# A change to a kernel

A Trainium2 kernel in raw Bass. Each change is traced through the code before it is run; then its result is given, and at the end why.

## The inputs

From the reference program:

~~~python
D_MODEL = 1024
BATCH = 1
SEQ = 512
DEPTH = 2
DEC_BATCH = 8
DEC_SEQ = 1
PAST_LEN = 2048
PAGE_SIZE = 128
N_META = 16
N_HEADS = 8
HEAD_DIM = 64
N_KV_HEADS = 4
GROUP = N_HEADS // N_KV_HEADS
ROT_DIM = HEAD_DIM // 4
ROPE_THETA = 500000.0
ATT_W = N_HEADS * HEAD_DIM
KV_W = N_KV_HEADS * HEAD_DIM
N_IDX_HEADS = 8
IDX_DIM = 64
IDX_ROT_DIM = IDX_DIM // 4
IDX_W_SCALE = (N_IDX_HEADS * IDX_DIM) ** -0.5
TOPK_MAX = 256
QBLOCK = 128
N_REC_HEADS = 4
REC_KEY_DIM = 128
REC_VAL_DIM = 128
REC_W = N_REC_HEADS * REC_KEY_DIM
REC_V = N_REC_HEADS * REC_VAL_DIM
REC_CHUNK = 64
D_FF = -(-8 * D_MODEL // (3 * 256)) * 256
EPS = 1e-6
SPLIT_SIZES = (ATT_W, KV_W, KV_W, N_IDX_HEADS * IDX_DIM, IDX_DIM, N_IDX_HEADS,
               REC_W, REC_W, REC_V, REC_V, D_MODEL, D_MODEL)
D_IN = sum(SPLIT_SIZES)
kernel_name = "meta_dsa_hgrn2_gated_hybrid_step"
_drawn_inputs = setup_inputs
def setup_inputs(seed: int = 0) -> dict:
    key = jax.random.key(seed)
    ks = jax.random.split(key, 24)
    f32 = jnp.float32
    n_pages = PAST_LEN // PAGE_SIZE
    n_pool = (DEC_BATCH * n_pages * 5) // 4
    def nrm(k, shape, scale):
        return jax.random.normal(k, shape, f32) * scale
    def gain(k, shape):
        return 1.0 + 0.01 * jax.random.normal(k, shape, f32)
    page_table = jax.random.permutation(ks[7], n_pool)[:DEC_BATCH * n_pages].reshape(DEC_BATCH, n_pages).astype(jnp.int32)
    return {
        "x_prompt": nrm(ks[0], (BATCH, SEQ, D_MODEL), 1.0),
        "x_sample": nrm(ks[1], (DEC_BATCH, DEC_SEQ, D_MODEL), 1.0),
        "cache_k": nrm(ks[2], (DEPTH, n_pool, PAGE_SIZE, N_KV_HEADS, HEAD_DIM), 1.0),
        "cache_v": nrm(ks[3], (DEPTH, n_pool, PAGE_SIZE, N_KV_HEADS, HEAD_DIM), 1.0),
        "cache_idx_k": nrm(ks[4], (DEPTH, n_pool, PAGE_SIZE, IDX_DIM), 1.0),
        "state_rec": nrm(ks[5], (DEPTH, DEC_BATCH, N_REC_HEADS, REC_KEY_DIM, REC_VAL_DIM), 0.5),
        "page_table": page_table,
        "meta_tokens": nrm(ks[6], (N_META, D_MODEL), 1.0),
        "w_in": nrm(ks[8], (DEPTH, D_MODEL, D_IN), D_MODEL ** -0.5),
        "norm_mix": gain(ks[9], (DEPTH, D_MODEL)),
        "q_norm": gain(ks[10], (DEPTH, HEAD_DIM)),
        "k_norm": gain(ks[11], (DEPTH, HEAD_DIM)),
        "lb_raw": nrm(ks[12], (DEPTH, REC_W), 0.1),
        "rec_norm": gain(ks[13], (DEPTH, REC_VAL_DIM)),
        "w_pa": nrm(ks[14], (DEPTH, ATT_W, D_MODEL), ATT_W ** -0.5),
        "w_pb": nrm(ks[15], (DEPTH, REC_V, D_MODEL), REC_V ** -0.5),
        "w_o": nrm(ks[16], (DEPTH, D_MODEL, D_MODEL), D_MODEL ** -0.5),
        "norm_ffn": gain(ks[17], (DEPTH, D_MODEL)),
        "w_gu": nrm(ks[18], (DEPTH, D_MODEL, 2 * D_FF), D_MODEL ** -0.5),
        "w_down": nrm(ks[19], (DEPTH, D_FF, D_MODEL), D_FF ** -0.5),
    }
def setup_inputs(seed=0):
    import zlib
    import numpy as np
    out = dict(_drawn_inputs(seed))
    spreads = {}
    factors = {'norm_mix': 4.014, 'q_norm': 8.0, 'k_norm': 5.218, 'rec_norm': 8.0, 'norm_ffn': 4.936}
    for name, (base, spread) in spreads.items():
        noise = np.random.default_rng([zlib.crc32(name.encode()), seed]).standard_normal(out[name].shape)
        drawn = base * np.exp(spread * noise) if base else spread * noise
        out[name] = __import__('jax').numpy.asarray(drawn.astype(out[name].dtype))
    for name, factor in factors.items():
        out[name] = (out[name] * factor).astype(out[name].dtype)
    return out
~~~

## The kernel

This version passes the check below. Parts that the changes do not touch are left out, as marked.

~~~python
def constants():
    import numpy as np
    P, T, TP = 128, 536, 528
    parts, where, at = [], {}, 0
    def add(name, a):
        nonlocal at
        full = np.zeros((P, a.shape[1]), np.float32)
        full[: a.shape[0]] = a
        where[name] = (at, a.shape[0], a.shape[1])
        parts.append(full)
        at += a.shape[1]
    i = np.arange(P)
# ... lines 13 to 49 left out
        half = 64 >> lev
# ... lines 51 to 54 left out
def build(nc, t, out):
# ... lines 56 to 61 left out
    P = 128
    DEPTH, DM, DFF = 2, 1024, 2816
    NP, NB = 512, 8
    META = 16
    TP = NP + META
    T = TP + NB
    HT = T // 2
    KT = DM // P
# ... lines 70 to 74 left out
    TILES = [(128 * j, min(128, TP - 128 * j)) for j in range(5)]
# ... lines 76 to 80 left out
    A_TILES = [12, 8, 9, 10, 11, 4, 5, 0, 1, 2, 3, 6, 7]
    UA, UB, UC, UP, UO = 0, 16, 32, 48, 64
# ... lines 83 to 110 left out
    BLOCKS = 17
# ... lines 112 to 114 left out
    for c in range(5):
        rec += [("decayed", c), ("rec_out", c), ("state", c)]
# ... lines 117 to 119 left out
    TAILS = [7, 3, 4, 5, 6]
    BLK = [(0, 0), (0, 1), (0, 2), (0, 4), (0, 3)] + [(n2, j) for n2 in range(1, 4) for j in range(4)]
# ... lines 122 to 134 stand in the diff
                 16: [("rec_out", 1)], 17: [("rec_out", 2)], 18: [("rec_out", 3)], 19: [("rec_out", 4)]}
# ... lines 136 to 143 stand in the diff
                 10: [("tail", 3), ("scores", 3, 1), ("diff", 5, 1)], 11: [("tail", 4), ("scores", 4, 1), ("diff", 6, 1)],
                 13: [("tail", 5), ("scores", 5, 1)],
                 14: [("tail", 6), ("scores", 6, 1), ("decayed_queries", 0), ("decayed_queries", 1)]}
    DVE_BEHIND = {0: [("scan", 0)], 1: [("scan", 2), ("diagonal", 0)], 2: [("diff", 0, 1), ("diagonal", 1)],
                  3: [("product", 0, 0), ("product", 0, 1)], 4: [("diff", 2, 0), ("scores", 0, 0)],
                  5: [("product", 1, 0), ("product", 1, 1)], 6: [("product", 2, 0), ("product", 2, 1), ("scores", 1, 0)],
                  7: [("diff", 4, 0), ("scores", 2, 0)], 8: [("product", 3, 0), ("product", 3, 1)],
                  9: [("product", 4, 0), ("product", 4, 1), ("scores", 3, 0)], 10: [("diff", 6, 0), ("scores", 4, 0)],
# ... lines 152 to 159 stand in the diff
        items.append("none")
    ITEM = {name: n for n, name in enumerate(items)}
# ... lines 162 to 164 left out
    with ctx:
        def sb(name, shape, dt=f32):
            return ctx.enter_context(nc.sbuf_tensor(name, shape, dt))
        def sem(name):
            return ctx.enter_context(nc.semaphore(name))
# ... lines 170 to 178 left out
        eps = sb("eps", [P, 1])
        state = sb("state", [P, 4, P])
# ... lines 181 to 216 left out
        row_st = sb("row_st", [P, 2, 4])
# ... lines 218 to 229 left out
        TB = T * 4
        A = place("proj_att", [P, 13, T], 0)
        PB0 = 29248
        B = place("proj_rec", [P, 16, T], PB0)
# ... lines 234 to 257 left out
        E = place("E", [P, 2, TP], o_ss)
        pT = place("pT", [P, 2, 5, P], o_ss + 2 * TP * 4)
        sel_turned = [place("sel_turned", [P, 512], o_ss)[:, :], state[:, :, :].rearrange("p a b -> p (a b)")]
        sq = place("sq", [P, 2, T], o_v)
        std = place("std", [P, T], o_v + 2 * TB)
        tmp = place("tmp", [P, 2, T], o_v + 3 * TB)
# ... lines 264 to 271 left out
        K = place_n("K", [P, 4, T], KT * TB + 16 * TP)
        X = [X0, X1, X2]
        s0 = place_n("s0", [P, 2, NB, P], 0)
        gate_out = place("gate_out", [P, 2, T], o_ss + 2 * TB)
        att_hl = place("att_hl", [P, 2, 4, T], o_tok, f32r)
# ... lines 277 to 279 left out
        decayed = place("decayed", [P, 2, 512], 6 * TB + 5 * 2048)
        Asc = place("Asc", [P, 4, 512], o_v)
        v_blk = place("v_blk", [NB, NB, P], o_v + 8192)
        k_s = place("k_s", [NB, 512], o_v + 12288)
# ... lines 284 to 294 left out
        acc = [ctx.enter_context(nc.psum_tensor(f"acc{i}", [P, 2, 512], f32)) for i in range(2)]
        work = [ctx.enter_context(nc.psum_tensor(f"work{i}", [P, 1024], f32)) for i in range(2)]
# ... lines 297 to 304 left out
        def C(name, rows=None):
            at, r, c = where[name]
# ... lines 307 to 316 left out
        turn_drained = [sem(f"turn_drained{i}") for i in range(2)]
        rec_filled = [sem(f"rec_filled{i}") for i in range(2)]
        rec_drained = [sem(f"rec_drained{i}") for i in range(2)]
        S = {n: sem(n) for n in (
            "vector_order scalar_order gpsimd_order loads_ready x_landed x_ready par_ready squares squares_used "
            "normed_hi normed_lo square_sum rec_acted gate_acted silu_done up_scaled qk_squares qk_normed roped dup_landed ki_dup_landed rope_landed "
            "page_rows_ready pages_gathered0 pages_gathered1 index_done dots_done topk bounds_exp x_turned "
            "weights_ready count_ready count_done list_part mask_counts slots_ready flag_ready "
# ... lines 325 to 331 stand in the diff
        def wait(eng, name, L, per, n):
            eng.wait_ge(S[name], L * per + n)
        def hold(eng):
            eng.sem_inc(S["held"], 1)
# ... lines 336 to 340 left out
        def wait_drained(eng, L, item):
            eng.wait_ge(drained[ITEM[item] % 2], L * (ITEMS // 2) + ITEM[item] // 2 + 2)
        def rec_full(n):
            return rec[n][0] in ("diagonal", "level")
        def rec_tile(name):
            n = REC[name]
            return work[1][:, :] if rec_full(n) else work[1][:, 512 * (n % 2):512 * (n % 2) + 512]
        def wait_rec_filled(eng, L, name):
            eng.wait_ge(rec_filled[REC[name] % 2], L * REC_ODD[REC[name] % 2] + REC[name] // 2 + 1)
            return rec_tile(name)
        def wait_rec_drained(eng, L, name):
# ... lines 352 to 362 stand in the diff
            def __init__(self, eng, s, L, per):
                self.eng, self.s, self.L, self.per, self.n = eng, s, L, per, 0
# ... lines 365 to 371 left out
        VEC, SCA = t["steps"]
# ... lines 373 to 376 left out
        def store_state(sync, L, h):
            wait(sync, "s0_ready", L, 32, 8 * h + 8)
            sync.dma_start(out[9][ds(L, 1), :, h, :, :].rearrange("l b k v -> k (l b) v"), s0[:, h % 2, :, :])\
                .then_inc(S["s0_stored"], 16)
        def relu_buf(m, n, w):
            return relu[0:n, m % 2, 0:w]
        block = ctx.enter_context(nc.Block())
# ... lines 384 to 624 left out
        def _(pe):
            ident = C("ident")
            def transpose(dst, src):
                k = src.shape[0]
                return pe.transpose(dst, src, ident[0:k, 0:k])
# ... lines 630 to 638 left out
            for L in range(DEPTH):
# ... lines 640 to 672 left out
                def rope_item(n):
# ... lines 674 to 676 left out
                    else:
                        at = A_TILES.index(n)
# ... lines 679 to 814 left out
                def slots(r):
                    ps = begin(("slots", r))
                    for m in range(4):
                        half, b = r // 2, 4 * (r % 2) + m
                        at = (m // 2) * 512 + (m % 2) * 137
# ... lines 820 to 869 left out
                def v_turn(c):
# ... lines 871 to 875 left out
                def sel_swap():
# ... lines 877 to 891 left out
                def qk(block):
                    n2, j = BLK[block]
                    r0, n = TILES[j]
                    for s in range(2):
                        pe.wait_ge(qk_drained[s], L * BLOCKS + block + 1)
                    hold(pe)
                    for c in range(0, WIDTH[j], 512):
                        w = min(512, WIDTH[j] - c)
                        for m in range(4) if j == 4 else [n2]:
                            for s in range(2):
                                p0 = 64 * s
                                key = A[p0:p0 + 64, 4 + m // 2, :] if 64 * (m % 2) == p0 else k_dup[p0:p0 + 64, m // 2, :]
                                query = A[p0:p0 + 64, m, r0:r0 + n]
                                if j == 4:
                                    query = A[p0:p0 + 64, :, :].rearrange("p a t -> p (a t)")[:, m * T + r0:m * T + r0 + 32]
                                out_rows = acc[s][32 * m:32 * m + 32, c // 512, 0:w] if j == 4 else acc[s][0:n, c // 512, 0:w]
                                mm = pe.matmul(out_rows, query, key[:, c:c + w], start=True, stop=True)
                                if c + w == WIDTH[j] and (j < 4 or m == 3):
# ... lines 910 to 916 stand in the diff
                    wait(pe, "probs", L, 2 * BLOCKS, 2 * block + s + 1)
# ... lines 918 to 928 stand in the diff
                    n, ps = TILES[j][1], pv_tile()
                    for s in range(2):
                        pe.wait_ge(turn_drained[s], L * BLOCKS + block + 1)
                    hold(pe)
                    for m in range(4) if j == 4 else [n2]:
                        at = m * n if j == 4 else 0
# ... lines 935 to 942 stand in the diff
                def rec_begin(name):
# ... lines 944 to 951 left out
                def sample_turn(name):
                    ps = rec_begin(name)
                    if name == "k_sample":
                        wait(pe, "keys", L, 4, 4)
# ... lines 956 to 973 left out
                def level(lev, hp):
                    ps, at = rec_begin(("level", lev, hp)), X[lev % 3]
# ... lines 976 to 981 left out
                def level_tail(lev):
# ... lines 983 to 985 left out
                    left, right = (K, B) if lev == 7 else (X[lev % 3], X[lev % 3])
                    for h in range(4):
                        mm = pe.matmul(tail_tile[:, h * 16:h * 16 + 16], left[:, h, 512:528], right[:, h, 512:528],
                                       start=True, stop=True)
                    mm.then_inc(S["tail_filled"], 1)
                def rank1(h):
                    if h == 0:
                        wait_rec_drained(pe, L, "k_sample")
# ... lines 994 to 1003 stand in the diff
                    for b in range(NB):
                        mm = pe.matmul(sample_tile(h)[:, b:b + 1], s0[:, h % 2, b, :], B[:, h, TP + b:TP + b + 1],
                                       start=True, stop=True)
                    return mm
                def late_sample(h):
                    wait(pe, "pv_drained", L, BLOCKS, BLOCKS)
                    rec_sample(h).then_inc(S["sample_filled"], 1)
# ... lines 1011 to 1029 left out
                def chunk_state(c):
                    n = TILES[c][1]
                    ps = rec_begin(("state", c))
                    wait_rec_drained(pe, L, ("decayed", c))
# ... lines 1034 to 1037 left out
                rec_step = {"v_turn": late_v_turn, "diagonal": diagonal, "level": level, "level_tail": level_tail,
                            "rank1": rank1, "rec_sample": late_sample, "decayed": chunk_decayed, "rec_out": chunk_out, "state": chunk_state}
                def rec_steps(steps):
                    for step in steps:
                        if isinstance(step, tuple):
                            rec_step[step[0]](*step[1:])
                        else:
# ... lines 1045 to 1058 stand in the diff
                    rec_steps(PE_AMID.get(block, ()))
# ... lines 1060 to 1070 stand in the diff
                hold(pe)
# ... lines 1072 to 1088 stand in the diff
                    for half in range(2):
# ... lines 1090 to 1096 stand in the diff
                hold(pe)
                for n in range(KT, 2 * KT):
                    unit(UP + n, n % 2, 4, rec_hl, 0, n % 2, OP // 2 + n // 2)
                wait(pe, "merged_hi", L, 8, 8)
                wait(pe, "merged_lo", L, 8, 8)
# ... lines 1102 to 1131 left out
        def _(act):
# ... lines 1133 to 1152 left out
            for L in range(DEPTH):
                so = Order(act, S["scalar_order"], L, SCA)
# ... lines 1155 to 1159 left out
                def split(u, slot, q, kt=KT):
                    act.wait_ge(raw_ready[slot], L * (UNITS // 4 * 16) + q * 16 + 16)
                    act.wait_ge(unit_done, L * UNITS + u + 1)
                    act.activation(w_hi[slot % 2][:, 0:kt, :], raw[slot][:, 0:kt, :], ACT.Copy).then_inc(hi_done, 1)
# ... lines 1164 to 1173 left out
                def qk_square(m):
                    at = A_TILES.index(order[m])
# ... lines 1176 to 1272 left out
                def behind(n):
# ... lines 1274 to 1281 left out
                    if n == 21:
                        for h in range(4):
                            wait(act, "forget", L, 4, h + 1)
                            act.activation(log_f[:, h, :], B[:, 4 + h, 0:TP], ACT.Ln).then_inc(S["log_forget"], 1)
# ... lines 1286 to 1294 left out
                for n in range(16):
                    split(UC + n + 2, (n + 2) % 4, (UC + n + 2) // 4, KT if n < 14 else 4)
                    act.wait_ge(taken[n % 2], L * (OUTS // 2) + (OC + n) // 2 + 2)
                    hold(act)
# ... lines 1299 to 1304 stand in the diff
                def rec_drain(dst, name, src=None):
                    ps = wait_rec_filled(act, L, name)
                    act.activation(dst, ps if src is None else src(ps), ACT.Copy).then_inc(rec_drained[REC[name] % 2], 1)
                def att_drain(block):
                    n2, j = BLK[block]
                    r0, n = TILES[j]
                    wait(act, "pv_filled", L, BLOCKS, block + 1)
                    if block in SAMPLE_OF:
                        act.activation(B[:, 8 + SAMPLE_OF[block], TP:T], sample_tile(SAMPLE_OF[block]), ACT.Copy)\
                            .then_inc(S["sample_drained"], 1)
                    if j == 4:
                        act.activation(A[:, 0:4, r0:r0 + n], pv_tile()[:, 0:4 * n].rearrange("p (m t) -> p m t", t=n), ACT.Copy)\
                            .then_inc(S["pv_drained"], 1)
                    else:
                        act.activation(A[:, n2, r0:r0 + n], pv_tile()[:, 0:n], ACT.Copy).then_inc(S["pv_drained"], 1)
# ... lines 1320 to 1324 left out
                def level_exp(lev, half):
                    hs, w = HALVES[lev], (512 if HALVES[lev] >= 16 else TP)
                    wait(act, "lev_diff", L, 14, 2 * lev + half + 1)
                    at = X[lev % 3][:, :, 0:w].rearrange("p h (b c) -> p h b c", c=2 * hs)
                    at = at[:, :, :, 0:hs] if half else at[:, :, :, hs:]
# ... lines 1330 to 1342 left out
                def query_exp():
                    wait_rec_filled(act, L, ("level", 5, 1))
                    wait(act, "tail_filled", L, 5, TAILS.index(5) + 1)
                    act.activation(X2[:, :, :], B[:, 4:8, 0:TP], ACT.Exp).then_inc(S["decay_last"], 1)
                def decayed_drain(c):
                    n = TILES[c][1]
                    rec_drain(decayed[0:n, c % 2, :], ("decayed", c), lambda ps: ps[0:n, :])
                def sample_drain(h):
                    wait(act, "sample_filled", L, 2, h - 1)
                    act.activation(B[:, 8 + h, TP:T], sample_tile(h), ACT.Copy).then_inc(S["sample_drained"], 1)
                def out_drain(c):
                    r0, n = TILES[c]
                    rec_drain(B[:, 8:12, r0:r0 + n], ("rec_out", c),
                              lambda ps: ps.rearrange("p (h t) -> p h t", t=P)[:, :, 0:n])
                rec_step = {"exp": level_exp, "key_exp": key_exp, "v_turn": late_v_drain, "decayed": decayed_drain,
                            "rec_out": out_drain, "rec_sample": sample_drain}
                def rec_steps(steps):
                    for step in steps:
                        if isinstance(step, tuple):
                            rec_step[step[0]](*step[1:])
                        elif step == "last_decay":
# ... lines 1364 to 1371 stand in the diff
                        act.wait_ge(qk_drained[s], L * BLOCKS + block + 2)
                        act.activation(E[:, s, 0:w], E[:, s, 0:w], ACT.Exp, bias=row_st[:, s, 0:1],
                                       scale=-1.0, accum_out=row_st[:, s, 2:3]).then_inc(S["exps"], 1)
                def att_probs(block):
                    j, w = BLK[block][1], WIDTH[BLK[block][1]]
                    for s in range(2):
                        wait(act, "recips", L, BLOCKS, block + 1)
                        act.activation(E[:, s, 0:w], E[:, s, 0:w], ACT.Copy, scale=row_st[:, s, 3:4])\
                            .then_inc(S["probs"], 1)
                    for s in range(2):
                        act.wait_ge(turn_filled[s], L * BLOCKS + block + 1)
                        ps = turn_tile_of(s)
                        if j < 4:
# ... lines 1385 to 1392 stand in the diff
                    if 0 < block <= BLOCKS:
                        att_drain(block - 1)
                    rec_steps(ACT_AHEAD.get(block, ()))
# ... lines 1396 to 1428 stand in the diff
                act.wait_ge(S["s0_stored"], L * 64 + 64)
                hold(act)
                for k in range(KT):
                    split_merge(k + 10)
                    wait(act, "mixed", L, 8, k + 1)
                    act.activation(merged[:, 0, k, :], mix[:, k % 2, :], ACT.Copy).then_inc(S["merged_hi"], 1)
# ... lines 1435 to 1477 left out
        def _(vec):
# ... lines 1479 to 1532 left out
            for L in range(DEPTH):
# ... lines 1534 to 1681 left out
                def next_part():
                    part, n = rest_parts.pop(0)
                    part(n)
# ... lines 1685 to 1839 left out
                def sel_swap():
# ... lines 1841 to 1845 left out
                            vec.tensor_copy(A[64 * side:64 * side + 64, s:4:2, TP:T], src).then_inc(S["att_ready"], 1)
# ... lines 1847 to 1890 left out
                for n in range(10, 24):
# ... lines 1892 to 1895 left out
                        done += 1
                    if 14 <= n - 1 <= 17:
# ... lines 1898 to 1906 stand in the diff
                        TS(K[:, h, :], B[:, 4 + h, :], -1.0, 1.0, ALU.mult, ALU.add).then_inc(S["keys"], 1)
                    vec.wait_ge(S["state_stored"], L * 16 + 16)
                    vec.memset(state[:, :, :], 0.0).then_inc(S["state_cleared"], 1)
                def scan(h):
                    if h == 0:
                        wait(vec, "keys", L, 4, 4)
# ... lines 1913 to 1960 left out
                def decayed_keys(hp):
                    at = slice(2 * hp, 2 * hp + 2)
# ... lines 1963 to 1965 left out
                def decayed_queries(hp):
                    at = slice(2 * hp, 2 * hp + 2)
# ... lines 1968 to 1970 left out
                    TT(B[:, at, 0:TP], X2[:, at, :], B[:, at, 0:TP], ALU.mult).then_inc(S["q_decayed"], 1)
                def make_v_blk(h):
                    if h == 0:
                        wait_rec_drained(vec, L, "v_sample")
                    TT(v_blk[:, :, :], v_s[:, h * P:(h + 1) * P].unsqueeze(1).broadcast_to((NB, NB, P)),
                       C("ident")[0:8, 0:8].unsqueeze(2).broadcast_to((NB, NB, P)), ALU.mult)\
                        .then_inc(S["v_blk_ready"], 1)
                def state_step(c):
                    ps = wait_rec_filled(vec, L, ("state", c))
                    if c == 0:
                        wait(vec, "state_cleared", L, 1, 1)
                    for h in range(4):
                        if c:
                            wait(vec, "state_ready", L, 20, 4 * c - 3 + h)
                        STT(state[:, h, :], state[:, h, :], last_decay[:, h, c:c + 1], ps[:, h * P:(h + 1) * P],
                            ALU.mult, ALU.add).then_inc(S["state_ready"], 1)
                    vec.drain().then_inc(rec_drained[REC[("state", c)] % 2], 1)
                def sample_state(c):
# ... lines 1989 to 2003 stand in the diff
                            rec_step[step[0]](*step[1:])
                        else:
                            rec_once[step]()
                def att_scores(block):
# ... lines 2008 to 2012 left out
                    for s in range(2):
                        vec.wait_ge(qk_filled[s], L * BLOCKS + block + 1)
                        ps = acc[s][:, :, :].rearrange("p a b -> p (a b)")
                        if block:
                            vec.wait_ge(turn_filled[s], L * BLOCKS + block)
                        hold(vec)
                        vec.tensor_tensor_reduce(E[:, s, 0:w], ps[:, 0:w], mask, -ATT_SCALE, 3e38,
                                                 ALU.add, ALU.min, row_st[:, s, 0:1]).then_inc(qk_drained[s], 1)
                for block in range(STEPS):
                    if block < BLOCKS:
                        att_scores(block)
                    rec_steps(DVE_AHEAD.get(block, ()))
                    if block < BLOCKS:
# ... lines 2026 to 2064 stand in the diff
                    wait(vec, "merged_hi", L, 8, k + 1)
                    TT(merged[:, 1, k, :], mix[:, k % 2, :], merged[:, 0, k, :].bitcast(f32), ALU.subtract)\
                        .then_inc(S["merged_lo"], 1)
                for k in range(KT):
                    wait_unit(vec, L, UP + KT + k)
                    if k >= 2:
                        wait(vec, "merged_lo", L, 8, k - 1)
                    take(TT(halves(mix[:, k % 2, :]), acc[k % 2][:, :, 0:HT], halves(gate_in(1, k)), ALU.mult), k)
                    vec.wait_ge(taken[k % 2], L * (OUTS // 2) + OP // 2 + KT // 2 + k // 2 + 2)
                    TT(mix[:, k % 2, :], mix[:, k % 2, :], att_part(k), ALU.add).then_inc(S["mixed"], 1)
# ... lines 2075 to 2080 left out
                def x_update(k, i):
                    TT(halves(x[:, k, :]), acc[i][:, :, 0:HT], halves(x[:, k, :]), ALU.add).then_inc(taken[i], 1)
# ... lines 2083 to 2092 left out
                for part in range(2):
# ... lines 2094 to 2110 left out
                    if part == 0:
                        with vec.Fori(0, 4) as g:
                            for i in range(2):
                                wait_unit(vec, L, UD[part] + g * 4 + 2 * i + 1)
                                xk = x[:, ds(g * 2 + i, 1), :].rearrange("p a (b c) -> p (a b) c", b=2)
                                TT(xk, acc[i][:, :, 0:HT], xk, ALU.add).then_inc(taken[i], 1)
# ... lines 2117 to 2122 left out
                if ITEM.get("none") is not None:
                    wait_filled(vec, L, "none")
# ... lines 2125 to 2131 stand in the diff
         (2, 8, 1, 256), (2, 8, 1, 256), (2, 8, 1, 64), (2, 8, 4, 128, 128)]
_SHAPES = [(1, 512, 1024), (8, 1, 1024), (2, 1, 528, 4, 64), (2, 1, 528, 4, 64), (2, 1, 528, 64), (2, 1, 4, 128, 128),
# ... lines 2134 to 2155 left out
~~~

## The check

Each version is built for the chip and then run in the instruction-level simulator with its race detector on. The run must end, and the outputs must be finite and agree with the reference within bounds. A version can fail by a data race, a semaphore race, a deadlock, NaN or inf, wrong values, a read of memory that it has not written, or a refusal by the build. The simulator fills memory that was never written with NaN and refuses most reads of bytes that still belong to an earlier tile.

## Change 1, to the kernel above

~~~diff
--- before.py
+++ after.py
@@ -122,13 +122,13 @@
     PE_AHEAD = {1: [("diagonal", 0)], 2: [("diagonal", 1)], 4: [("level", 0, 0)], 6: [("level", 1, 0)],
                 7: [("level", 2, 0)], 9: [("level", 3, 0), ("level_tail", 3)], 10: [("level", 4, 0), ("level_tail", 4)],
                 12: [("level", 5, 0), ("level_tail", 5)], 13: [("level", 6, 0), ("level_tail", 6)]}
-    PE_AMID = {0: ["v_sample", "k_sample"], 3: [("v_turn", 3), ("v_turn", 4), ("level_tail", 7)], 4: [("level", 0, 1)],
+    PE_AMID = {3: [("v_turn", 3), ("v_turn", 4)], 4: [("level", 0, 1)],
                6: [("level", 1, 1)], 7: [("level", 2, 1)], 9: [("level", 3, 1)], 10: [("level", 4, 1)],
                12: [("level", 5, 1)], 13: [("level", 6, 1)], 14: [("decayed", 0)], 15: [("decayed", 1)],
                16: [("decayed", 2)], 17: [("decayed", 3)], 18: [("decayed", 4)]}
-    PE_BEHIND = {14: [("rec_out", 0), ("state", 0), ("rank1", 0)], 15: [("rec_out", 1), ("state", 1), ("rank1", 1)],
+    PE_BEHIND = {3: [("level_tail", 7)], 14: [("rec_out", 0), ("state", 0), ("rank1", 0)], 15: [("rec_out", 1), ("state", 1), ("rank1", 1)],
                  16: [("rec_out", 2), ("state", 2), ("rank1", 2)], 17: [("rec_out", 3), ("state", 3)],
-                 18: [("rec_out", 4), ("state", 4)], 19: [("rec_sample", 2), ("rank1", 3), ("rec_sample", 3)]}
+                 18: [("rec_out", 4), ("state", 4)]}
     SAMPLE_OF = {15: 0, 16: 1}
     ACT_AHEAD = {3: [("exp", 0, 1)], 4: [("exp", 1, 0)], 5: [("exp", 2, 0)], 6: ["last_decay"], 8: [("exp", 4, 0)],
                  11: [("exp", 6, 0)], 12: [("key_exp", 1)], 13: [("key_exp", 4)], 15: [("rec_out", 0)],
@@ -136,8 +136,8 @@
     ACT_BEHIND = {0: ["v_sample", "k_sample"], 2: [("exp", 0, 0)], 3: [("v_turn", 3), ("v_turn", 4)], 4: [("exp", 1, 1)],
                   5: [("exp", 2, 1)], 6: [("exp", 3, 0)], 7: [("exp", 3, 1)], 8: [("exp", 4, 1)], 9: [("exp", 5, 0)],
                   10: [("exp", 5, 1)], 11: [("exp", 6, 1), ("key_exp", 0)], 12: [("key_exp", 2), ("key_exp", 3)],
-                  13: ["query_exp"], 14: [("decayed", 0)], 15: [("decayed", 1)], 16: [("decayed", 2)], 17: [("decayed", 3)],
-                  18: [("decayed", 4)], 19: [("rec_sample", 2), ("rec_sample", 3)]}
+                  13: ["query_exp"], 14: [("decayed", 0)], 15: [("decayed", 1)], 16: [("decayed", 2)], 17: [("decayed", 3), "att_hi"],
+                  18: [("decayed", 4)]}
     DVE_AHEAD = {0: ["keys"], 1: [("scan", 1)], 2: [("scan", 3), ("diff", 0, 0)], 3: [("diff", 1, 0)],
                  4: [("tail", 7), ("diff", 1, 1)], 5: [("scores", 0, 1), ("diff", 2, 1)], 6: [("diff", 3, 0)],
                  7: [("scores", 1, 1), ("diff", 3, 1)], 8: [("scores", 2, 1), ("diff", 4, 1)], 9: [("diff", 5, 0)],
@@ -152,8 +152,8 @@
                   11: [("product", 5, 0), ("product", 5, 1)], 12: [("product", 6, 0), ("product", 6, 1), ("scores", 5, 0)],
                   13: [("decayed_keys", 0), ("decayed_keys", 1), ("scores", 6, 0)], 14: [("v_blk", 0)],
                   15: [("state", 0), ("sample_state", 0), ("v_blk", 1)], 16: [("state", 1), ("sample_state", 1), ("v_blk", 2)],
-                  17: [("state", 2)], 18: [("state", 3)],
-                  19: [("state", 4), ("sample_state", 2), ("v_blk", 3), ("sample_state", 3)]}
+                  17: [("state", 2), "att_lo"],
+                  18: [("state", 3), ("sample_state", 2), ("v_blk", 3)], 19: [("state", 4)]}
     items += ["rec_sums"] + [("rec_spread", h) for h in range(4)]
     items += ["norm2"]
     if len(items) % 2:
@@ -325,7 +325,7 @@
             "masks_ready setup rows_ready k_gathered0 k_gathered1 k_gathered2 k_gathered3 v_gathered exps recips probs pv_filled pv_drained keys state_cleared tail_filled tail_drained rank_filled sample_filled sample_drained mask_final mask_copied att_hi att_lo q_sel_ready "
             "sel_scores sel_exp sel_probs_ready sel_out att_ready tok_stored "
             "forget scores_cleared log_forget decay_sum lev_diff lev_exp lev_ready q_decayed decay_last k_exp k_decayed state_ready state_stored "
-            "v_blk_ready s0_landed0 s0_landed1 s0_ready s0_stored rec_squares rec_squares_used rec_root rec_f rec_hi rec_lo mixed merged_hi merged_lo "
+            "v_blk_ready s0_landed0 s0_landed1 s0_ready s0_stored rec_squares rec_root rec_f rec_hi rec_lo mixed merged_hi merged_lo "
             "x_updated act_done hid_hi hid_lo held y_ready y_stored0 y_stored1 "
             "gate_spilled0 gate_spilled1 gate_back0 gate_back1").split()}
         NORMS = 2
@@ -352,11 +352,17 @@
             eng.wait_ge(rec_drained[REC[name] % 2], L * REC_ODD[REC[name] % 2] + REC[name] // 2 + 1)
         def turn_tile_of(s):
             return work[0][:, 512 * s:512 * s + 512]
+        def last_turn(s):
+            return acc[s][0:16, 1, 0:128]
+        def short_turned(s):
+            return pT[:, s, :, :].rearrange("p c t -> p (c t)")
         def pv_tile():
             return work[0][:, 0:128]
         tail_tile = acc[0][0:16, 1, 32:96]
-        def rank_tile(half):
-            return acc[half][:, 1, :]
+        def squared(h):
+            return sq[:, h, :] if h < 2 else tmp[:, h - 2, :]
+        def rank_tile(h, half):
+            return work[1][:, 512 * half:512 * half + 512] if h == 3 else acc[half][:, 1, :]
         def sample_tile(h):
             return work[0][:, 512 * (h // 3) + 128:512 * (h // 3) + 136]
         class Order:
@@ -910,7 +916,7 @@
                                     mm.then_inc(qk_filled[s], 1)
                 def turn(block, s):
                     n2, j = BLK[block]
-                    n, ps = TILES[j][1], turn_tile_of(s)
+                    ps = turn_tile_of(s)
                     if L * BLOCKS + block:
                         pe.wait_ge(turn_drained[s], L * BLOCKS + block)
                         wait(pe, "pv_drained", L, BLOCKS, block)
@@ -918,11 +924,8 @@
                     hold(pe)
                     for c in range(j + 1):
                         w = min(P, WIDTH[j] - c * P)
-                        if j == 4:
-                            mm = pe.matmul(ps[0:w, c * 64:c * 64 + 64], E[:, s, c * P:c * P + w],
-                                           ident.rearrange("p (m t) -> p m t", t=32)[:, :, 0:16], start=True, stop=True)
-                        else:
-                            mm = transpose(ps[0:w, c * n:c * n + n], E[0:n, s, c * P:c * P + w])
+                        at = ps[0:w, c * P:c * P + P] if c < 4 else last_turn(s)
+                        mm = transpose(at, E[:, s, c * P:c * P + w])
                     mm.then_inc(turn_filled[s], 1)
                 def pv(block):
                     n2, j = BLK[block]
@@ -935,8 +938,9 @@
                         for c in range(j + 1):
                             w = min(P, WIDTH[j] - c * P)
                             for s in range(2):
+                                right = short_turned(s)[0:w, c * 64 + at:c * 64 + at + n] if j == 4 else pT[0:w, s, c, 0:n]
                                 mm = pe.matmul(ps[64 * s:64 * s + 64, at:at + n], tok[0:w, c, 256 + m * 64:320 + m * 64],
-                                               pT[0:w, s, c, at:at + n], start=c == 0, stop=c == j)
+                                               right, start=c == 0, stop=c == j)
                     if block in SAMPLE_OF:
                         mm = rec_sample(SAMPLE_OF[block])
                     mm.then_inc(S["pv_filled"], 1)
@@ -994,10 +998,13 @@
                         wait(pe, "tail_drained", L, 5, 5)
                     else:
                         wait(pe, "s0_ready", L, 32, 8 * h)
+                    if h == 3:
+                        wait_rec_drained(pe, L, ("rec_out", 4))
+                        wait_rec_drained(pe, L, ("state", 4))
                     wait(pe, "v_blk_ready", L, 4, h + 1)
                     hold(pe)
                     for half in range(2):
-                        pe.matmul(rank_tile(half), k_s[:, h * P:(h + 1) * P], v_blk[:, half * 4:half * 4 + 4, :],
+                        pe.matmul(rank_tile(h, half), k_s[:, h * P:(h + 1) * P], v_blk[:, half * 4:half * 4 + 4, :],
                                   start=True, stop=True).then_inc(S["rank_filled"], 1)
                 def rec_sample(h):
                     wait(pe, "s0_ready", L, 32, 8 * h + 8)
@@ -1045,14 +1052,17 @@
                             sample_turn(step)
                 pe.wait_ge(taken[0], L * (OUTS // 2) + OP // 2 + 1)
                 pe.wait_ge(taken[1], L * (OUTS // 2) + OP // 2 + 1)
-                wait_drained(pe, L, "sel_swap")
-                wait_drained(pe, L, ("v_turn", 2))
                 hold(pe)
                 qk(0)
                 for block in range(STEPS):
                     rec_steps(PE_AHEAD.get(block, ()))
                     if block < BLOCKS - 1:
                         qk(block + 1)
+                    if block == 0:
+                        wait_drained(pe, L, "sel_swap")
+                        wait_drained(pe, L, ("v_turn", 2))
+                        hold(pe)
+                        rec_steps(["v_sample", "k_sample"])
                     if block < BLOCKS:
                         turn(block, 0)
                         turn(block, 1)
@@ -1060,11 +1070,9 @@
                     if block < BLOCKS:
                         pv(block)
                     rec_steps(PE_BEHIND.get(block, ()))
-                for name in (("state", 4), ("rec_out", 4)):
-                    wait_rec_drained(pe, L, name)
                 wait(pe, "pv_drained", L, BLOCKS, BLOCKS)
                 wait(pe, "tail_drained", L, 5, 5)
-                wait(pe, "sample_drained", L, 4, 4)
+                wait(pe, "s0_ready", L, 32, 24)
                 hold(pe)
                 wait(pe, "att_hi", L, 4, 4)
                 wait(pe, "att_lo", L, 4, 4)
@@ -1072,17 +1080,22 @@
                 def att_unit(n):
                     unit(UP + n, n % 2, 4, att_hl, 0, n % 2, OP // 2 + n // 2)
                 att_unit(0)
+                late_sample(2)
+                att_unit(1)
+                rank1(3)
+                att_unit(2)
+                late_sample(3)
+                att_unit(3)
+                wait(pe, "sample_drained", L, 4, 4)
+                hold(pe)
                 ps = begin("rec_sums")
                 for h in range(4):
                     wait(pe, "rec_squares", L, 4, h + 1)
                     for half in range(2):
                         mm = pe.matmul(pair(ps)[32 * h:32 * h + 32, half, :], C("ones")[:, 0:32],
-                                       sq[:, h % 2, half * HT:(half + 1) * HT], start=True, stop=True)
-                    if h < 2:
-                        mm.then_inc(S["rec_squares_used"], 1)
+                                       squared(h)[:, half * HT:(half + 1) * HT], start=True, stop=True)
                 finish(mm, "rec_sums")
-                att_unit(1)
-                att_unit(2)
+                att_unit(4)
                 for h in range(4):
                     ps = begin(("rec_spread", h))
                     wait(pe, "rec_root", L, 1, 1)
@@ -1090,7 +1103,7 @@
                         mm = pe.matmul(pair(ps)[:, half, :], C("ones")[32 * h:32 * h + 1, :],
                                        std[32 * h:32 * h + 1, half * HT:(half + 1) * HT], start=True, stop=True)
                     finish(mm, ("rec_spread", h))
-                for n in range(3, KT):
+                for n in range(5, KT):
                     att_unit(n)
                 wait(pe, "rec_hi", L, 4, 4)
                 wait(pe, "rec_lo", L, 4, 4)
@@ -1299,6 +1312,7 @@
                     act.activation(gate_out[:, n % 2, :], gate_out[:, n % 2, :], ACT.Sigmoid).then_inc(S["gate_acted"], 1)
                     spill_gate(n)
                     behind(n + 8)
+                so(act.activation(row_st[:, 0, 1:2], eps[:, 0:1], ACT.Exp))
                 for e in range(2):
                     act.wait_ge(S[f"gate_spilled{e}"], L * 128 + 128)
                 hold(act)
@@ -1364,8 +1378,17 @@
                             last_decays()
                         elif step == "query_exp":
                             query_exp()
+                        elif step == "att_hi":
+                            att_high()
                         else:
                             rec_drain((v_s if step == "v_sample" else k_s)[:, :], step, lambda ps: ps[0:NB, :])
+                def att_high():
+                    wait(act, "pv_drained", L, BLOCKS, BLOCKS)
+                    wait(act, "att_ready", L, 4, 4)
+                    act.wait_ge(S["tok_stored"], L * 144 + 144)
+                    hold(act)
+                    for n in range(4):
+                        act.activation(att_hl[:, 0, n, :], A[:, n, :], ACT.Copy).then_inc(S["att_hi"], 1)
                 def att_exps(block):
                     w = WIDTH[BLK[block][1]]
                     for s in range(2):
@@ -1385,8 +1408,11 @@
                             act.activation(pT[:, s, 0:j + 1, :], ps[:, 0:(j + 1) * P].rearrange("p (c t) -> p c t", t=P),
                                            ACT.Copy).then_inc(turn_drained[s], 1)
                         else:
-                            so(act.activation(pT[:, s, 0:4, 0:64], ps[:, 0:256].rearrange("p (c t) -> p c t", t=64), ACT.Copy))
-                            act.activation(pT[0:16, s, 4, 0:64], ps[0:16, 256:320], ACT.Copy).then_inc(turn_drained[s], 1)
+                            so(act.activation(short_turned(s)[:, 0:256].rearrange("p (m t) -> p m t", t=16),
+                                              ps.rearrange("p (m t) -> p m t", t=32)[:, :, 0:16], ACT.Copy))
+                            act.activation(short_turned(s)[0:16, 256:320].rearrange("p (m t) -> p m t", t=16),
+                                           last_turn(s).rearrange("p (m t) -> p m t", t=32)[:, :, 0:16],
+                                           ACT.Copy).then_inc(turn_drained[s], 1)
                 for block in range(STEPS):
                     if block < BLOCKS:
                         att_exps(block)
@@ -1396,33 +1422,31 @@
                     if block < BLOCKS:
                         att_probs(block)
                     rec_steps(ACT_BEHIND.get(block, ()))
-                wait(act, "pv_drained", L, BLOCKS, BLOCKS)
-                wait(act, "att_ready", L, 4, 4)
-                act.wait_ge(S["tok_stored"], L * 144 + 144)
-                hold(act)
-                for n in range(4):
-                    act.activation(att_hl[:, 0, n, :], A[:, n, :], ACT.Copy).then_inc(S["att_hi"], 1)
-                wait(act, "sample_drained", L, 4, 4)
+                def split_merge(n):
+                    split(UP + n, n % 4, UP // 4 + n // 4, 4 if n < 2 * KT else KT)
+                def rec_square(h):
+                    act.activation(squared(h), B[:, 8 + h, :], ACT.Square).then_inc(S["rec_squares"], 1)
+                split_merge(2)
+                sample_drain(2)
+                split_merge(3)
+                wait(act, "sample_drained", L, 4, 2)
                 wait_rec_drained(act, L, ("rec_out", 4))
                 wait_rec_drained(act, L, ("rec_out", 3))
-                def rec_square(h):
-                    if h >= 2:
-                        wait(act, "rec_squares_used", L, 2, h - 1)
-                    act.activation(sq[:, h % 2, :], B[:, 8 + h, :], ACT.Square).then_inc(S["rec_squares"], 1)
-                def split_merge(n):
-                    split(UP + n, n % 4, UP // 4 + n // 4, 4 if n < 2 * KT else KT)
-                for h in range(4):
-                    rec_square(h)
-                split_merge(2)
+                rec_square(0)
+                rec_square(1)
+                split_merge(4)
+                sample_drain(3)
+                wait(act, "sample_drained", L, 4, 4)
+                rec_square(2)
+                rec_square(3)
+                split_merge(5)
                 drain_to(halves(std[:, :]), "rec_sums", ACT.Sqrt, pair(work[slot_of("rec_sums")]), scale=1.0 / P,
                          bias=eps[:, 0:1])
-                split_merge(3)
-                split_merge(4)
+                split_merge(6)
                 for h in range(4):
                     wait(act, "rec_f", L, 4, h + 1)
                     act.activation(rec_hl[:, 0, h, :], B[:, 8 + h, :], ACT.Copy).then_inc(S["rec_hi"], 1)
-                for n in range(5, 8):
-                    split_merge(n)
+                split_merge(7)
                 split_merge(8)
                 split_merge(9)
                 wait(act, "rec_lo", L, 4, 4)
@@ -1898,9 +1922,12 @@
                         sel_dots(n - 15)
                     if n - 1 == 17:
                         sel_scores()
+                    if n - 1 == 22:
+                        next_part()
                     if n - 1 in (18, 19, 20, 21, 22):
                         (sel_rows, sel_weights, sel_probs, sel_pv, sel_swap)[n - 19]()
-                    next_part()
+                    if n - 1 != 22:
+                        next_part()
                 def make_keys():
                     wait(vec, "forget", L, 4, 4)
                     for h in range(4):
@@ -1989,15 +2016,20 @@
                     vec.wait_ge(S[f"s0_landed{c % 2}"], L * 32 + 16 * (c // 2) + 16)
                     for half in range(2):
                         wait(vec, "rank_filled", L, 8, 2 * c + half + 1)
-                        ps = rank_tile(half)
+                        ps = rank_tile(c, half)
                         for m in range(4):
                             b = 4 * half + m
                             STT(s0[:, c % 2, b, :], s0[:, c % 2, b, :], B[:, 4 + c, TP + b:TP + b + 1],
                                 ps[:, m * P:(m + 1) * P], ALU.mult, ALU.add).then_inc(S["s0_ready"], 1)
+                def att_low():
+                    for n in range(4):
+                        wait(vec, "att_hi", L, 4, n + 1)
+                        TT(att_hl[:, 1, n, :], A[:, n, :], att_hl[:, 0, n, :].bitcast(f32), ALU.subtract)\
+                            .then_inc(S["att_lo"], 1)
                 rec_step = {"scan": scan, "diagonal": diagonal, "diff": level_diff, "product": level_product,
                             "scores": level_scores, "tail": tail_scores,
                             "decayed_keys": decayed_keys, "decayed_queries": decayed_queries, "v_blk": make_v_blk, "state": state_step, "sample_state": sample_state}
-                rec_once = {"keys": make_keys}
+                rec_once = {"keys": make_keys, "att_lo": att_low}
                 def rec_steps(steps):
                     for step in steps:
                         if isinstance(step, tuple):
@@ -2026,39 +2058,38 @@
                         wait(vec, "exps", L, 2 * BLOCKS, 2 * block + 2)
                         vec.reciprocal(row_st[:, :, 3], row_st[:, :, 2]).then_inc(S["recips"], 1)
                     rec_steps(DVE_BEHIND.get(block, ()))
-                for n in range(4):
-                    wait(vec, "att_hi", L, 4, n + 1)
-                    TT(att_hl[:, 1, n, :], A[:, n, :], att_hl[:, 0, n, :].bitcast(f32), ALU.subtract)\
-                        .then_inc(S["att_lo"], 1)
-                wait(vec, "sample_drained", L, 4, 4)
-                wait_rec_drained(vec, L, ("rec_out", 4))
-                wait_rec_drained(vec, L, ("rec_out", 3))
-                hold(vec)
                 def att_merge(k):
                     wait_unit(vec, L, UP + k)
                     if k == 0:
                         vec.wait_ge(S["gate_back0"], L * 16 + 16)
                         hold(vec)
                     take(TT(halves(att_part(k)), acc[k % 2][:, :, 0:HT], halves(gate_in(0, k)), ALU.mult), k)
+                att_merge(0)
+                sample_state(3)
+                att_merge(1)
+                att_merge(2)
+                wait(vec, "sample_drained", L, 4, 4)
+                wait_rec_drained(vec, L, ("rec_out", 4))
+                wait_rec_drained(vec, L, ("rec_out", 3))
+                hold(vec)
                 for h in range(4):
                     vo(TT(B[:, 12 + h, :], B[:, 12 + h, :], B[:, 8 + h, :], ALU.mult))
-                att_merge(0)
+                att_merge(3)
                 wait_drained(vec, L, "rec_sums")
                 vec.reciprocal(std[:, :], std[:, :]).then_inc(S["rec_root"], 1)
                 vo.settle()
-                att_merge(1)
-                att_merge(2)
+                att_merge(4)
                 for h in range(4):
                     ps = wait_filled(vec, L, ("rec_spread", h))
                     STT(halves(B[:, 8 + h, :]), halves(B[:, 12 + h, :]), par[:, 18:19], pair(ps), ALU.mult, ALU.mult)\
                         .then_inc(S["rec_f"], 1)
                     vec.drain().then_inc(drained[slot_of(("rec_spread", h))], 1)
                 for h in range(4):
-                    att_merge(h + 3)
                     wait(vec, "rec_hi", L, 4, h + 1)
                     TT(rec_hl[:, 1, h, :], B[:, 8 + h, :], rec_hl[:, 0, h, :].bitcast(f32), ALU.subtract)\
                         .then_inc(S["rec_lo"], 1)
-                att_merge(7)
+                    if h < 3:
+                        att_merge(h + 5)
                 vec.wait_ge(S["gate_back1"], L * 16 + 16)
                 hold(vec)
                 def merged_low(k):
@@ -2125,7 +2156,7 @@
                     hold(vec)
                     vec.drain().then_inc(drained[1], 1)
                 vo.end()
-_STEPS = (173, 8)
+_STEPS = (173, 9)
 _INS = ["x_prompt", "x_sample", "cache_k", "cache_v", "cache_idx_k", "state_rec", "page_table", "meta_tokens", "w_in",
         "norm_mix", "q_norm", "k_norm", "lb_raw", "rec_norm", "w_pa", "w_pb", "w_o", "norm_ffn", "w_gu", "w_down"]
 _OUTS = [(1, 512, 1024), (8, 1, 1024), (2, 1, 528, 256), (2, 1, 528, 256), (2, 1, 528, 64), (2, 1, 4, 128, 128),
~~~

### Trace

1. The diff in order.
- `PE_AMID`/`PE_BEHIND`: `v_sample` and `k_sample` leave AMID 0, `("level_tail", 7)` goes from AMID 3 to BEHIND 3, and step 19's samples and `rank1` 3 leave.
- `ACT_BEHIND`/`DVE_BEHIND`: `"att_hi"`/`"att_lo"` join step 17; `sample_state` 2 and `v_blk` 3 go to 18; `sample_state` 3 leaves.
- Semaphore `rec_squares_used` is removed.
- Helpers: `last_turn` (acc bank 1), `short_turned` (pT), `squared` (sq, tmp), `rank_tile(h, half)` (work[1] for h 3).
- `turn`, `pv` and the ACT drain: new layout for j == 4.
- PE start: two drained waits move behind qk(0) and qk(1).
- Merge phase: reordered on PE, ACT and DVE.
- ACT: one extra Exp into `row_st[:, 0, 1:2]`; `_STEPS` 8 to 9.
- DVE: `sel_swap` goes after `next_part` at n - 1 == 22.

2. Layout of the j == 4 turn. `BLK[3] = (0, 4)` and `TILES[4] = (512, 16)`. Scores fill rows 32m to 32m+31 for m 0..3, so E has all 128 rows. The transpose of `E[:, s, c * P:c * P + w]` puts row 32m+t of chunk c at `ps` column 128c + 32m + t for c < 4. `ps.rearrange("p (m t) -> p m t", t=32)[:, :, 0:16]` gives 16 groups of 16, hence 256 columns at 64c + 16m + t. `pv` reads `c * 64 + at` with `at = m * n = 16m`; for c = 4 that is 256 + 16m, where the second copy writes `short_turned(s)[0:16, 256:320]`. The layouts agree. For j < 4, n is 128, so `c * P` equals the old `c * n`.

3. Does `last_turn(s)`, `acc[s][0:16, 1, 0:128]`, meet another user of bank 1? Block 3's scores there were read by DVE before its exps and probs, and `turn` waits on `probs`. `qk(4)` is issued earlier, but tile j = 3 should be 512 wide, one bank; WIDTH is left out, yet j + 1 = 4 chunks of 128 agrees. `att_scores(4)` waits `turn_filled` of block 3 and reads bank 0. `tail_tile` is in the same bank of acc[0]: `level_tail` 7 now follows `pv(3)`, which waits `turn_drained[s]`, incremented by the ACT instruction that reads `last_turn`. Had it stayed in AMID it would have overwritten the tile; the move closes that.

4. Start of attention. `qk(0)` writes acc and still waits both `taken`. The moved waits protect work[0] and work[1]: turn(0) and the sample turns come after them. Columns 528:536 of A, written by `sel_swap`, are read only by qk(3), issued at step 2, after the wait. Could `k_sample` before turn(0) deadlock? It needs `keys`, made in DVE_AHEAD 0 straight after `att_scores(0)`, which needs only qk(0). `v_sample` and `k_sample` are drained in ACT_BEHIND 0, after turn(0) is issued; neither blocks PE. Whether qk(0)'s operands were ordered by the removed waits depends on lines left out (the roped and dup waits).

5. `sel_swap` after `next_part` on DVE: the waits in that part are left out. The two final items named by PE, `sel_swap` and v_turn 2, are separate names, and the printed lines show no cycle between them.

6. `att_hi` at step 17. ACT's own `att_drain(16)` runs earlier in step 17, so `pv_drained` = 17 is reached; tok's last PE reads precede it. `tok_stored` is waited as before. DVE's `att_lo` comes after `state` 2, and ACT needs PE's decayed(3) first, which needs nothing from DVE later than `state` 2. Whether tensors behind tok sit under `att_hl`'s 2 * 4 * 536 * 4 = 17152 bytes is not printed.

7. Merge phase, PE against DVE. PE: att_unit 0, late_sample 2 (`s0_ready` 24), att_unit 1, rank1 3, att_unit 2, late_sample 3 (`s0_ready` 32), att_unit 3. DVE: att_merge 0, `sample_state(3)` (`rank_filled` 8), att_merge 1, 2. att_unit 2 needs att_merge 0 taken: done first. late_sample 3 needs `sample_state(3)`: fed by rank1 3, already issued. att_unit 3 needs att_merge 1: next on DVE. No cycle. `v_blk` 3 comes after `sample_state(2)` waited `rank_filled` 6, so rank1 2 has finished reading v_blk.

8. Merge phase, ACT. By the diff's placement split n needs unit n - 2 finished. Split 2 needs unit 0; sample_drain 2; split 3 needs unit 1; split 4 needs unit 2; sample_drain 3 needs late_sample 3; split 5 needs unit 3; then rec_sums. PE unit 4 uses split 4; rec_spread waits `rec_root`, which DVE makes after rec_sums drains. Split 6 needs unit 4, split 7 unit 5, 8 unit 6, 9 unit 7. Units 6 and 7 need att_merge 4 and 5; merge 5 follows `rec_lo` 0, whose `rec_hi` ACT issues before split 7. It unwinds.

9. PSUM in the tail. `rank_tile(3)` takes both banks of work[1]; rank1 3 waits `rec_out` 4 and `state` 4 drained. Its reader is finished at `s0_ready` 32, waited by late_sample 3 before rec_sums. Units overwrite acc bank 1 only after `s0_ready` 24, the end of `sample_state(2)`, so rank 2's tile is drained. Sample tiles in work[0] are closed by `sample_drained` 4 ahead of rec_sums. The Trainium skill calls two engines in one bank and quadrant a collision; each pair here has a semaphore.

10. SBUF of `squared`. tmp starts at o_v + 3 * 2144 = o_v + 6432 and ends at o_v + 10720; `v_blk` covers o_v + 8192 to 12288. Can rec_square 2 overwrite v_blk while rank1 3 reads it? ACT first does sample_drain 3: `sample_filled` comes after `s0_ready` 32, after `rank_filled` 8. Closed. sq over Asc: `rec_out` 3 and 4 are drained first. Four separate squares remove the need for `rec_squares_used`, and every printed use is gone.

11. The Exp writes `row_st` column 1; the printed users take 0, 2 and 3. It is one new `so`, and 8 to 9 matches; the two copies in the drain still hold one `so`. The four `vo` calls only moved, so 173 stands.

12. Remaining exposure: att_merge 0 now waits `gate_back0` before `sample_state(3)`. If that load were queued behind the store of head 3, it would hang; the queue is left out, and the store and the load are not printed as linked.

13. Forecast: the printed lines close every collision. The riskiest access is tmp over v_blk, closed by sample_drain 3's wait on `sample_filled`. The hidden DMA order for `gate_back0` and qk(0)'s operand waits leave some doubt; a pass is expected.

Verdict before the run: it passes the check (chance of passing: 75 in 100).

### Result

The version passed the check. It also gave the right result on a Trainium2 chip.

## Why change 1 passed

A near version failed with a data race:

~~~text
PsumBankConflict: PSUM bank conflict (core 0): Activation READ(acc0) and the earlier PE WRITE(acc0) both use PSUM bank 1, partitions 0-31, and nothing orders them: the earlier instruction is PE instruction #2699 and engine Activation is only synchronized with PE instructions through #2685.
Prior Instruction I-5173 :  PE Matmult out=[dt.float32@acc0_set+544:[[1024, 16], [1, 16]]] in=[dt.float32@proj_rec_51_set+512:[[8576, 128], [1, 16]], dt.float32@K_84_set+512:[[2144, 128], [1, 16]]] start_tensor_calc=True stop_tensor_calc=True tile_size=(128, 32) tile_position=(0, 0) 
[cut]
~~~

From that version to this one:

~~~diff
--- before.py
+++ after.py
@@ -123,9 +123,9 @@
                 7: [("level", 2, 0)], 9: [("level", 3, 0), ("level_tail", 3)], 10: [("level", 4, 0), ("level_tail", 4)],
                 12: [("level", 5, 0), ("level_tail", 5)], 13: [("level", 6, 0), ("level_tail", 6)]}
-    PE_AMID = {3: [("v_turn", 3), ("v_turn", 4), ("level_tail", 7)], 4: [("level", 0, 1)],
+    PE_AMID = {3: [("v_turn", 3), ("v_turn", 4)], 4: [("level", 0, 1)],
                6: [("level", 1, 1)], 7: [("level", 2, 1)], 9: [("level", 3, 1)], 10: [("level", 4, 1)],
                12: [("level", 5, 1)], 13: [("level", 6, 1)], 14: [("decayed", 0)], 15: [("decayed", 1)],
                16: [("decayed", 2)], 17: [("decayed", 3)], 18: [("decayed", 4)]}
-    PE_BEHIND = {14: [("rec_out", 0), ("state", 0), ("rank1", 0)], 15: [("rec_out", 1), ("state", 1), ("rank1", 1)],
+    PE_BEHIND = {3: [("level_tail", 7)], 14: [("rec_out", 0), ("state", 0), ("rank1", 0)], 15: [("rec_out", 1), ("state", 1), ("rank1", 1)],
                  16: [("rec_out", 2), ("state", 2), ("rank1", 2)], 17: [("rec_out", 3), ("state", 3)],
                  18: [("rec_out", 4), ("state", 4)]}
~~~

The delicate place is bank 1 of acc[0]. `last_turn(s)` is `acc[s][0:16, 1, 0:128]`, new in this change, and `tail_tile` is `acc[0][0:16, 1, 32:96]`: same bank, same rows, columns 32 to 95 shared.

The near version ran `("level_tail", 7)` in `PE_AMID[3]`, after both turns of block 3 but before `pv(3)`. Its message shows the PE write at `acc0_set+544`, which is 512 + 32, the first tail column, with inputs from `proj_rec` and `K` at column 512. That is `level_tail(7)` at h = 0, the level whose operands are `(K, B)`. The Activation reader is cut off; it is likely the copy from `last_turn(0)`. PE had not yet waited for that copy, so write and read were unordered.

Here the step stands in `PE_BEHIND[3]`, after `pv(3)`. That function first runs `pe.wait_ge(turn_drained[s], L * BLOCKS + block + 1)` for both s, and the `last_turn` copy is the instruction that increments `turn_drained[s]`. PE therefore issues the tail only after the read has completed.

The deciding rule is in the message and in the Trainium skill's PSUM page: two engines on one bank and quadrant must be ordered, whichever addresses they use.

The trace in hindsight. The forecast was right. Step 3 decided it: it named `last_turn`, `tail_tile`, the wait in `pv(3)` and the move of `level_tail` 7, which is what the near version's message confirms.

One false step. Step 4 says columns 528:536 of A "are read only by qk(3)"; `att_high` and `att_low` also read `A[:, n, :]` in full, `att_high` after `wait(act, "att_ready", L, 4, 4)`.

Steps 4, 5, 6, 8 and 12 leaned on left-out lines: qk(0)'s operand waits, the reordered part around `sel_swap`, the memory under `att_hl`, the offset in `split`, and the queue behind `gate_back0`. The pass settles them for the simulated run, and the separate chip result was also right.

To carry over. When a change parks a result in a PSUM bank that another step already uses, check that the writing engine waits for the reader's drain semaphore before that step, not merely that the step is issued later.
